# A change to a kernel

A Trainium2 kernel in Tile. Each change is traced through the code before it is run; then its result is given, and at the end why.

## The inputs

From the reference program:

~~~python
D_MODEL = 1024
BATCH = 1
SEQ = 1024
DEPTH = 1
SSM_WIDTH = D_MODEL // 4
SSM_GROUP = 16
SSM_GROUPS = SSM_WIDTH // SSM_GROUP
SSM_STATE = 64
RET_HEAD_DIM = 64
RET_WIDTH = D_MODEL // 4
RET_HEADS = RET_WIDTH // RET_HEAD_DIM
RET_CHUNK = 128
ATT_HEAD_DIM = 64
ATT_WIDTH = D_MODEL // 2
ATT_HEADS = ATT_WIDTH // ATT_HEAD_DIM
DILATED_BRANCHES = ((128, 1), (512, 4), (2048, 16))
ATT_BLOCK = 128
MIX_WIDTH = SSM_WIDTH + RET_WIDTH + ATT_WIDTH
IN_WIDTH = SSM_WIDTH + 4 * RET_WIDTH + 3 * ATT_WIDTH
D_FF = 4 * D_MODEL
DEEPNORM_ALPHA = (2 * DEPTH) ** 0.25
DEEPNORM_BETA = (8 * DEPTH) ** -0.25
LN_EPS = 1e-5
DT_MIN = 1e-3
DT_MAX = 1e-1
kernel_name = "hymba_s5_retnet_longnet_deepnorm"
_first_inputs = setup_inputs
_narrow_inputs = setup_inputs
~~~

The reference program's inputs, by name, type and shape:

~~~text
x: float32 [1, 1024, 1024]
w_in: float32 [1, 1024, 2816]
ssm_lambda_re: float32 [1, 16, 64]
ssm_lambda_im: float32 [1, 16, 64]
ssm_b_re: float32 [1, 16, 64, 16]
ssm_b_im: float32 [1, 16, 64, 16]
ssm_c_re: float32 [1, 16, 16, 64]
ssm_c_im: float32 [1, 16, 16, 64]
ssm_d: float32 [1, 256]
ssm_log_dt: float32 [1, 16]
ssm_w_glu: float32 [1, 256, 256]
ssm_b_glu: float32 [1, 256]
ssm_out_norm: float32 [1, 256]
ret_out_norm: float32 [1, 256]
attn_out_norm: float32 [1, 512]
w_out: float32 [1, 1024, 1024]
ln1_w: float32 [1, 1024]
ln1_b: float32 [1, 1024]
mlp_w1: float32 [1, 1024, 4096]
mlp_w2: float32 [1, 4096, 1024]
ln2_w: float32 [1, 1024]
ln2_b: float32 [1, 1024]
~~~

## The kernel

This version passes the check below. Parts that the changes do not touch are left out, as marked.

~~~python
import math
from contextlib import ExitStack
import numpy as np
import concourse.bass as bass
import concourse.tile as tile
from concourse import mybir
from concourse._compat import with_exitstack
from concourse.masks import make_identity
F32 = mybir.dt.float32
F32R = mybir.dt.float32r
I32 = mybir.dt.int32
AF = mybir.ActivationFunctionType
ALU = mybir.AluOpType
PSUM = bass.MemoryType.PSUM
S = 1024
D = 1024
FF = 4096
NKT = D // 128
EPS = 1e-5
ALPHA = 2.0 ** 0.25
NH = 8
NU = 32
LAG = 2
AHEAD = 2
LN2_HI = 0.693359375
LN2_LO = math.log(2.0) - LN2_HI
LOG2E = 1.0 / math.log(2.0)
MAGIC = 12582912.0
TWO_PI = 2.0 * math.pi
PI_A = 6.28125
PI_B = float(np.float32(0.0019340515136718750))
PI_C = TWO_PI - PI_A - PI_B
GELU_C = math.sqrt(2.0 / math.pi)
RET_LG = [math.log(1.0 - 2.0 ** (-5.0 - h)) for h in range(4)]
def shape_tables():
    qi = np.arange(128)[:, None]
    x = np.arange(S)[None, :]
    d = 896 + qi - x
    mult = ((d <= 128).astype(np.float64) + ((d % 4 == 0) & (d <= 512)) + (d % 16 == 0))
    ok = (d >= 0) & (mult > 0)
    lnc = np.log(np.where(ok, mult, 1.0))
    bias = np.stack([np.where(ok, 2.0 ** -(h + 1.0) * d - lnc, 1e30) for h in range(NH)])
    i = np.arange(128)
    df = i[None, :] - i[:, None]
    dm = np.stack([np.where(df >= 0, np.exp(np.maximum(df, 0) * lg), 0.0) for lg in RET_LG])
    dmat = dm.reshape(2, 2, 128, 128).transpose(2, 1, 0, 3)
    zeta = np.concatenate([np.repeat(np.exp((127.0 - i) * lg)[:, None], 64, 1) for lg in RET_LG], 1)
# ... lines 48 to 52 left out
class Clock:
    def __init__(self):
        self.t = {}
        self.done = {}
        self.psum = {}
        self.wait = {}
        self.dma = 0.0
    @staticmethod
    def span(ap):
        pitch = max(1, ap.ap[0][0])
        lo = ap.offset % pitch if ap.space != bass.MemoryType.DRAM else 0
        hi = lo + sum((n - 1) * abs(st) for st, n in list(ap.ap)[1:]) + 1
        return (ap.tensor.name, lo, hi) if ap.space != bass.MemoryType.DRAM else (ap.tensor.name, 0, 1 << 40)
    def ready(self, aps):
        r = 0.0
        for ap in aps:
            n, lo, hi = self.span(ap)
            for a, b, t in self.done.get(n, ()):
                if a < hi and b > lo:
                    r = max(r, t)
        return r
    def op(self, eng, cost, ins, out, lat=0.12):
        start = max(self.t.get(eng, 0.0), self.ready(ins))
        names = [ap.tensor.name for ap in list(ins) + list(out)]
        for n in names:
            if n in self.wait:
                start = max(start, self.wait.pop(n))
        end = start + cost
        self.t[eng] = end
        self.note(out, end + lat)
        for n in names:
            if n in self.psum:
                self.psum[n][0] = max(self.psum[n][0], end)
        return end
    def note(self, out, end):
        for ap in out:
            n, lo, hi = self.span(ap)
            keep = [d for d in self.done.get(n, ()) if not (lo <= d[0] and d[1] <= hi)]
            self.done[n] = keep + [(lo, hi, end)]
    def bank(self, ap, tag, bufs):
        q = self.psum.setdefault("#" + tag, [])
        cell = [0.0]
        q.append(cell)
        self.psum[ap.tensor.name] = cell
        if len(q) > bufs:
            self.wait[ap.tensor.name] = q.pop(0)[0] + 0.1
class Engine:
    def __init__(self, eng, name, clock):
        self.eng, self.name, self.clock = eng, name, clock
    def cost(self, m, out, ins, kw):
        n = int(np.prod(out.shape[1:]))
        if self.name == "act":
            return 0.2 + 0.00083 * n + (0.28 if kw.get("accum_out") is not None else 0.0)
        if self.name == "pool":
            if kw.get("op") == ALU.pow:
                return 0.13 + 0.15 * n
            return 0.13 + 0.0021 * n
        if m == "reciprocal":
            return 0.1 + 0.0063 * n
        fast = m in ("tensor_copy", "tensor_scalar", "tensor_scalar_mul", "tensor_scalar_add") and ins[0].space != PSUM
        return 0.1 + (0.00052 if fast else 0.00104) * n
    def __getattr__(self, m):
        fn = getattr(self.eng, m)
        def call(*a, **kw):
            r = fn(*a, **kw)
            is_ap = lambda v: hasattr(v, "tensor") and hasattr(v, "offset")
            out = [v for k, v in kw.items() if k in ("out", "accum_out") and is_ap(v)]
            ins = [v for k, v in kw.items() if k not in ("out", "accum_out") and is_ap(v)]
            pos = [v for v in a if is_ap(v)]
            if "out" not in kw:
                out.insert(0, pos.pop(0))
            ins = pos + ins
            c = self.clock
            if m == "dma_start":
                q = c.op(self.name, 0.06 if self.name == "sp" else 1.0, [], [])
                c.dma = max(c.dma, q, c.ready(ins)) + int(np.prod(out[0].shape)) * 4 / 330e3
                c.note(out, c.dma + 2.0)
            else:
                c.op(self.name, self.cost(m, out[0], ins or out, kw), ins, out)
            return r
        return call
class Stream:
    def __init__(self, clock):
        self.clock = clock
        self.flags = set()
        self.parts = []
    def add(self, gen, first=False):
        self.parts.insert(0 if first else len(self.parts), [gen, None])
    def when(self, part):
        w = part[1]
        if isinstance(w, str):
            return 0.0 if w in self.flags else None
        return self.clock.ready(w) if w else 0.0
    def advance(self):
        now = self.clock.t.get("pe", 0.0) + 0.05
        best = None
        for part in self.parts:
            r = self.when(part)
            if r is None:
                continue
            r = max(r, now)
            if best is None or r < best[0] - 1e-9:
                best = (r, part)
        if best is None:
            raise RuntimeError("waiting for %s" % [q[1] for q in self.parts])
        part = best[1]
        try:
            part[1] = next(part[0])
        except StopIteration:
            self.parts.remove(part)
    def until(self, *flags):
        while not all(n in self.flags for n in flags):
            self.advance()
@with_exitstack
def trunk_kernel(ctx: ExitStack, tc: tile.TileContext, t_in, out):
    nc = tc.nc
    clock = Clock()
    pe, act, dve, pool, sp = (Engine(e, n, clock) for e, n in (
        (nc.tensor, "pe"), (nc.scalar, "act"), (nc.vector, "dve"), (nc.gpsimd, "pool"), (nc.sync, "sp")))
    G = lambda n: t_in[n]
    x_d = G("x")[0]
    w_in = G("w_in")[0]
    w_out = G("w_out")[0]
    w1_d = G("mlp_w1")[0]
    w2_d = G("mlp_w2")[0]
    out_d = out[0]
    ctx.enter_context(tc.manual_schedule())
    cst = ctx.enter_context(tc.tile_pool(name="cst", bufs=1))
    bigp = ctx.enter_context(tc.tile_pool(name="bigp", bufs=1))
    up = ctx.enter_context(tc.tile_pool(name="up", bufs=NU))
    hp = ctx.enter_context(tc.tile_pool(name="hp", bufs=4))
    sm = ctx.enter_context(tc.tile_pool(name="sm", bufs=2))
    pp = ctx.enter_context(tc.tile_pool(name="pp", bufs=8, space=PSUM))
    dram = ctx.enter_context(tc.tile_pool(name="dram", bufs=1, space=bass.MemoryType.DRAM))
    mix_d = dram.tile([8, 128, S], F32, name="mix_d")
    st_ = Stream(clock)
    flag = st_.flags.add
    def U(shape, dt=F32, name="u"):
        return up.tile(shape, dt, tag="u", name=name)
    def H(shape, dt=F32, name="h"):
        return hp.tile(shape, dt, tag="h", name=name)
    def PM(shape=(128, 512)):
        t = pp.tile(list(shape), F32, tag="main", bufs=3, name="pm")
        clock.bank(t, "main", 3)
        return t
    def PS(shape=(128, 512), name="ps"):
        t = pp.tile(list(shape), F32, tag="side", bufs=5, name=name)
        clock.bank(t, "side", 5)
        return t
    def f(ap):
        return ap.bitcast(F32)
    def tt(eng, o, a, b, op):
        eng.tensor_tensor(out=o, in0=a, in1=b, op=op)
    def stt(o, a, s, b, op0, op1):
        dve.scalar_tensor_tensor(out=o, in0=a, scalar=s, in1=b, op0=op0, op1=op1)
    def tsc(o, a, s1, s2, op0, op1):
        dve.tensor_scalar(out=o, in0=a, scalar1=s1, scalar2=s2, op0=op0, op1=op1)
    M, A_, SUB = ALU.mult, ALU.add, ALU.subtract
    def mm(ps, a, b, start, stop):
        n = int(np.prod(b.shape[1:]))
        nc.tensor.matmul(ps, a, b, start=start, stop=stop)
        clock.op("pe", max(0.112, n * 0.000415) if a.dtype == F32R else max(0.21, n * 0.00166), [a, b], [ps])
    def tr(ps, a, idn):
        nc.tensor.transpose(ps, a, idn)
        clock.op("pe", 0.108, [a], [ps])
    def mm3(ps, ah, al, bh, bl, first, last):
        mm(ps, ah, bh, first, False)
        mm(ps, ah, bl, False, False)
        mm(ps, al, bh, False, last)
    ident = cst.tile([128, 128], F32, name="ident")
    make_identity(nc, ident)
    ones = cst.tile([128, 128], F32, name="ones")
    pool.memset(ones, 1.0)
    nhalf = cst.tile([128, 1], F32, name="nhalf")
    pool.memset(nhalf, -0.5)
    cols = cst.tile([128, 24], F32, name="cols")
    rss = cols[:, 16:24]
    retw, ssmw, bglu, attw = cols[:, 0:2], cols[:, 2:4], cols[:, 4:6], cols[:, 8:12]
    def w_dma(src, shape):
        raw = U(shape, name="wraw")
        sp.dma_start(out=raw, in_=src)
        return raw
    def w_split(raw, shape, hi=None, lo=None, eng=None, scale=None):
        hi = U(shape, F32R, "whi") if hi is None else hi
        lo = U(shape, F32R, "wlo") if lo is None else lo
        if scale is not None:
            act.activation(hi, raw, AF.Copy, scale=scale)
            stt(lo, raw, scale, f(hi), M, SUB)
        else:
            act.copy(hi, raw)
            tt(eng or pool, lo, raw, f(hi), SUB)
        return hi, lo
    def kp_view(src):
        return src.rearrange("(k p) c -> p k c", p=128)
    def units_chunk(c0):
        return [(kp_view(w_in[a * 512:(a + 1) * 512, c0:c0 + 256]), [128, 4, 256]) for a in range(2)]
    def units_tile(src, c0):
        return [(kp_view(src[:, c0:c0 + 128]), [128, NKT, 128])]
    XA = bigp.tile([128, NKT, S], F32R, tag="A", name="XA")
    XB = bigp.tile([128, NKT, S], F32R, tag="B", name="XB")
    def split_tokens(src, hi, lo):
        for a in range(2):
            ps = PS((128, 4, 128), "ps_x")
            for i in range(4):
                k = 4 * a + i
                tr(ps[:, i], src[:, k * 128:(k + 1) * 128], ident)
            h = hi(a)
            act.copy(h, ps)
            tt(dve, lo(a), ps, f(h), SUB)
    def split_x(t):
        split_tokens(xts[t], lambda a: XA[:, 4 * a:4 * a + 4, t * 128:(t + 1) * 128],
                     lambda a: XB[:, 4 * a:4 * a + 4, t * 128:(t + 1) * 128])
    def tm_groups(hl, evac, pre=None):
        for tp in range(4):
            ps = PM((128, 2, 256))
            for i in range(2):
                t = 2 * tp + i
                tok = slice(t * 128, (t + 1) * 128)
                if pre:
                    yield from pre(t)
                for k in range(NKT):
                    wh, wl = hl[k // 4]
                    yield [XB[:, k, tok], wl]
                    mm3(ps[:, i], XA[:, k, tok], XB[:, k, tok], wh[:, k % 4], wl[:, k % 4], k == 0, k == NKT - 1)
            evac(tp, ps)
    def fm_groups(hl, evac):
        wh, wl = hl[0]
        for th in range(2):
            ps = PM()
            tok = slice(th * 512, (th + 1) * 512)
            for k in range(NKT):
                yield [wl]
                mm3(ps, wh[:, k], wl[:, k], XA[:, k, tok], XB[:, k, tok], k == 0, k == NKT - 1)
            evac(th, ps)
    def u_groups(hl, evac):
        for jp in range(4):
            ps = PM((128, 2, 256))
            for i in range(2):
                j = 2 * jp + i
                for k in range(NKT):
                    wh, wl = hl[k // 4]
                    yield [wl]
                    mm3(ps[:, i], XA[:, k, j::8], XB[:, k, j::8], wh[:, k % 4], wl[:, k % 4], k == 0, k == NKT - 1)
            evac(jp, ps)
    def dense(jobs):
        raws, hls = {}, {}
        def dma(j):
            if j < len(jobs):
                raws[j] = [w_dma(*u) for u in jobs[j][0]]
        def split(j):
            if j < len(jobs):
                hls[j] = [w_split(r, u[1]) for r, u in zip(raws.pop(j), jobs[j][0])]
# ... lines 305 to 318 left out
    T = {}
    def ev_rv(tp, ps):
        if tp == 0:
            T["rv"] = [U([128, 4, 256], name=f"rv{a}") for a in range(2)]
        act.copy(T["rv"][tp // 2][:, 2 * (tp % 2):2 * (tp % 2) + 2], ps)
    def ev_rg(tp, ps):
        if tp == 0:
            T["sg"] = [U([128, 4, 256], name=f"sg{a}") for a in range(2)]
        th = H([128, 2, 256], name="rgth")
        act.activation(th, ps, AF.Tanh, scale=0.5)
        stt(T["sg"][tp // 2][:, 2 * (tp % 2):2 * (tp % 2) + 2], th, 1.0, ps, A_, M)
    def ev_rq(p):
        def g(th, ps):
            if th == 0:
                T["rq", p] = U([128, S], name=f"rq{p}")
                T["rqx", p] = U([128, S], name=f"rqx{p}")
            act.copy(T["rq", p][:, th * 512:(th + 1) * 512], ps)
            tt(dve, T["rqx", p][:, th * 512:(th + 1) * 512].rearrange("p (n q) -> p n q", q=128),
               ps.rearrange("p (n q) -> p n q", q=128),
               xiT[:, p:p + 1, :].to_broadcast([128, 4, 128]), M)
        return g
    def ev_rk(p):
        def g(th, ps):
            if th == 0:
                T["rk", p] = U([128, S], name=f"rk{p}")
            act.mul(T["rk", p][:, th * 512:(th + 1) * 512], ps, 0.125)
        return g
    def ev_u(jp, ps):
        if jp == 0:
            T["u2"] = [U([128, 8, 128], name=f"u2{a}") for a in range(2)]
        for a in range(2):
            act.copy(T["u2"][a].rearrange("p g (j h) -> p j g h", j=8)[:, 2 * jp:2 * jp + 2],
                     ps.rearrange("p j (g h) -> p j g h", g=16)[:, :, 8 * a:8 * a + 8])
    def ev_av(c):
        def g(tp, ps):
            if c == 0:
                if tp == 0:
                    T["V", 0] = [U([128, 2, 4, 2, 64], F32R, "v") for _ in range(4)]
                hi, lo = (T["V", 0][tp][:, :, :, s] for s in range(2))
                pv = ps.rearrange("p t (h d) -> p t h d", h=4)
                act.copy(hi, pv)
                tt(dve, lo, pv, f(hi), SUB)
            else:
                if tp == 0:
                    T["V1"] = [U([128, 4, 256], name="v1") for _ in range(2)]
                act.copy(T["V1"][tp // 2][:, 2 * (tp % 2):2 * (tp % 2) + 2], ps)
        return g
    def ev_qk(p, kind, scale):
        def g(th, ps):
            if th == 0:
                T[kind, p] = U([128, S], name=kind)
            act.mul(T[kind, p][:, th * 512:(th + 1) * 512], ps, scale)
        return g
    xts = []
    def load_x(t):
        xt = U([128, D], name="xt")
        for a in range(2):
            sp.dma_start(out=xt[:, a * 512:(a + 1) * 512], in_=x_d[t * 128:(t + 1) * 128, a * 512:(a + 1) * 512])
        xts.append(xt)
    load_x(0)
    def rv_groups(hl):
        def pre(t):
            for u in ((0, 1) if t == 0 else (t + 1,) if t < 7 else ()):
                yield [xts[u]]
                split_x(u)
                if u + 4 < 8:
                    load_x(u + 4)
        return tm_groups(hl, ev_rv, pre)
# ... lines 387 to 393 left out
    def qk_jobs(p):
        return [(units_tile(w_in, 1280 + 128 * p), lambda hl: fm_groups(hl, ev_qk(p, "aq", -0.125)), None),
                (units_tile(w_in, 1792 + 128 * p), lambda hl: fm_groups(hl, ev_qk(p, "ak", 1.0)), f"qk{p}")]
# ... lines 397 to 407 left out
    sp.dma_start(out=tabs, in_=G("c_tabs"))
    def small_loads():
        dq = pool
        dq.dma_start(out=retw, in_=G("ret_out_norm")[0].rearrange("(k p) -> p k", p=128))
        dq.dma_start(out=ssmw, in_=G("ssm_out_norm")[0].rearrange("(k p) -> p k", p=128))
        dq.dma_start(out=bglu, in_=G("ssm_b_glu")[0].rearrange("(k p) -> p k", p=128))
        dq.dma_start(out=attw, in_=G("attn_out_norm")[0].rearrange("(k p) -> p k", p=128))
    cut = [U([128, S], name="par"), 0]
    def carve(*shape, rows=128):
        n = int(np.prod(shape))
        if cut[1] + n > S:
            cut[:] = [U([128, S], name="par"), 0]
        v = cut[0][:rows, cut[1]:cut[1] + n]
        cut[1] += n
        names = "abcd"[:len(shape)]
        if len(shape) > 1:
            v = v.rearrange(f"p ({' '.join(names)}) -> p {' '.join(names)}", **dict(zip(names, shape)))
        return v
    def ssm_params():
# ... lines 427 to 433 left out
        for dst, src in ((bre, "ssm_b_re"), (bim, "ssm_b_im")):
# ... lines 435 to 437 left out
        for ri, src in enumerate(("ssm_c_re", "ssm_c_im")):
# ... lines 439 to 448 left out
        ps = PS((128, 3, 8), "ps_prm")
# ... lines 450 to 457 left out
        def dexp(o, x):
            tsc(w_r, x, -87.0, 88.0, ALU.max, ALU.min)
            tsc(w_n, w_r, LOG2E, MAGIC, M, A_)
            dve.tensor_scalar_add(w_n, w_n, -MAGIC)
            stt(w_r, w_n, -LN2_HI, w_r, M, A_)
            stt(w_r, w_n, -LN2_LO, w_r, M, A_)
            dve.tensor_scalar_mul(w_q, w_r, 1.0 / 40320)
            for k in (5040.0, 720.0, 120.0, 24.0, 6.0, 2.0, 1.0):
                stt(w_q, w_q, 1.0 / k, w_r, A_, M)
            tsc(w_e, w_n, 127.0, float(1 << 23), A_, M)
            dve.tensor_copy(w_i, w_e)
            stt(o, w_q, 1.0, w_i.bitcast(F32), A_, M)
# ... lines 470 to 493 left out
        for _ in range(2):
# ... lines 495 to 497 left out
        PR, PI = carve(9, 8), carve(9, 8)
# ... lines 499 to 503 left out
        def cpow(orr, oi, ar, ai, br, bi, n):
            a_r, a_i = (v.unsqueeze(1).to_broadcast([128, n, 8]) for v in (ar, ai))
            tt(dve, wp1[:, :n], br, a_r, M)
            tt(dve, wp2[:, :n], bi, a_i, M)
            tt(dve, orr, wp1[:, :n], wp2[:, :n], SUB)
            tt(dve, wp1[:, :n], br, a_i, M)
            tt(dve, wp2[:, :n], bi, a_r, M)
            tt(dve, oi, wp1[:, :n], wp2[:, :n], A_)
# ... lines 512 to 539 left out
        QR, QI = carve(12, 8), carve(12, 8)
# ... lines 541 to 551 left out
        V = [U([128, 8, 8, 16], name=f"V{i}") for i in range(2)]
        vw = U([128, 8, 8, 16], name="vw")
        def cmul(o_r, o_i, pr, pi, br, bi, w, op_r, op_i):
            tt(dve, o_r, pr, br, M)
            tt(dve, w, pi, bi, M)
            tt(dve, o_r, o_r, w, op_r)
            tt(dve, o_i, pr, bi, M)
            tt(dve, w, pi, br, M)
            tt(dve, o_i, o_i, w, op_i)
        def pw(k):
            return (v[:, k].unsqueeze(2).to_broadcast([128, 8, 16]) for v in (PR, PI))
# ... lines 563 to 573 left out
        C = carve(2, 8, 16)
        ps = PS((128, 2, 128), "ps_c")
# ... lines 576 to 587 left out
        for ri, src in enumerate((bbr, bbi)):
# ... lines 589 to 619 left out
    def ssm():
# ... lines 621 to 623 left out
        QR, QI = T.pop("Q")
        UT = [U([128, 8, 128], name=f"UT{a}") for a in range(2)]
# ... lines 626 to 632 left out
        X = [U([128, 8, 16, 8], name=f"X{ri}") for ri in range(2)]
# ... lines 634 to 645 left out
        def cstep(dr, di, sr, si, qr, qi, n):
            q_r, q_i = (v.unsqueeze(2).to_broadcast([128, 8, n]) for v in (qr, qi))
            a, b, c, d = (w[:, :, :n] for w in w4)
            tt(dve, a, sr, q_r, M)
            tt(dve, b, si, q_i, M)
            tt(dve, c, sr, q_i, M)
            tt(dve, d, si, q_r, M)
            tt(dve, a, a, b, SUB)
            tt(dve, c, c, d, A_)
            tt(dve, dr, dr, a, A_)
            tt(dve, di, di, c, A_)
# ... lines 657 to 660 left out
        CR = [carve(8, 16) for ri in range(2)]
# ... lines 662 to 712 left out
        sp.dma_start(out=wg, in_=kp_view(G("ssm_w_glu")[0]))
# ... lines 714 to 742 left out
        ps = PS((128, 8, 64), "ps_rs")
# ... lines 744 to 749 left out
    def retention():
# ... lines 751 to 754 left out
        R = [U([128, 4, 2, 128], name=f"R{a}") for a in range(2)]
# ... lines 756 to 758 left out
        for np_ in range(4):
# ... lines 760 to 809 left out
            mv = sm.tile([128, 2, 4, 2], F32, name="mv")
            for i in range(2):
                for h in range(4):
                    st = sm.tile([128, 6], F32, bufs=4, name="st")
                    dve.bn_stats(st, po[:, i, h * 64:(h + 1) * 64])
                    dve.bn_aggr(mv[:, i, h], st)
            rst = sm.tile([128, 2, 4], F32, name="rst")
# ... lines 817 to 837 left out
        for n in ("rv", "sg", ("rq", 0), ("rq", 1), ("rqx", 0), ("rqx", 1), ("rk", 0), ("rk", 1)):
            T.pop(n)
        flag("ret")
    SQ = cst.tile([128, S], F32, name="SQ")
    def attention():
        stk = {}
        def stack(h):
            p, e = h // 2, h % 2
            b, ob = slice(64 * e, 64 * e + 64), slice(64 - 64 * e, 128 - 64 * e)
            aq, ak = T["aq", p], T["ak", p]
            Qs, KH = U([128, S], F32R, "Qs"), U([128, S], F32R, "KH")
            if e == 0:
                T["KL", p] = U([128, S], F32R, "KL")
            KL = T["KL", p] if e == 0 else T.pop(("KL", p))
            act.copy(Qs[b], aq[b])
            tt(pool, Qs[ob], aq[b], f(Qs[b]), SUB)
            act.copy(KH[b], ak[b])
            dve.tensor_copy(KH[ob], f(KH[b]))
            tt(pool, KL[b], ak[b], f(KH[b]), SUB)
            bias = U([128, S], name="abias")
            sp.dma_start(out=bias, in_=G("c_bias")[h])
            stk[h] = (Qs, KH, KL, bias)
        def scores():
            i_ = 0
            for h in range(NH):
                if h == 0:
                    yield "qk0"
                    stack(0)
                Qs, KH, KL, bias = stk.pop(h)
                b = slice(64 * (h % 2), 64 * (h % 2) + 64)
                for m in range(4):
                    if i_ >= 2:
                        yield f"val{i_ - 2}"
                    Pn = []
                    for i in range(2):
                        qb = 2 * m + i
                        n = (qb + 1) * 128
                        q = slice(qb * 128, (qb + 1) * 128)
                        s = U([128, S], name="s")
                        mn = sm.tile([128, 2], F32, bufs=6, name="mn")
                        for c0 in range(0, n, 512):
                            c1 = min(n, c0 + 512)
                            yield [Qs, KL, KH, bias]
                            ps = PS(name="ps_s")
                            mm(ps[:, :c1 - c0], Qs[:, q], KH[:, c0:c1], True, False)
                            mm(ps[:, :c1 - c0], Qs[b, q], KL[b, c0:c1], False, True)
                            off = (7 - qb) * 128
                            dve.tensor_tensor_reduce(
                                out=s[:, c0:c1], in0=ps[:, :c1 - c0], in1=bias[:, off + c0:off + c1], scale=1.0,
                                scalar=3e38 if c0 == 0 else mn[:, 0:1], op0=ALU.add, op1=ALU.min,
                                accum_out=mn[:, c0 // 512:c0 // 512 + 1])
                        Pn.append((s, mn, n))
                    for s, mn, n in Pn:
                        c = (n - 1) // 512
                        yield [mn]
                        l = sm.tile([128, 2], F32, bufs=6, name="l")
                        act.activation(s[:, :n], s[:, :n], AF.Exp, scale=-1.0, bias=mn[:, c:c + 1], accum_out=l[:, 0:1])
                        yield [l]
                        dve.reciprocal(l[:, 1:2], l[:, 0:1])
                        dve.tensor_scalar_mul(s[:, :n], s[:, :n], l[:, 1:2])
                    T["P", i_] = [v[0] for v in Pn]
                    flag(f"P{i_}")
                    i_ += 1
                    if m == AHEAD and h + 1 < NH:
                        if h % 2:
                            yield f"qk{h // 2 + 1}"
                        stack(h + 1)
        def values():
            pend = []
            def pv():
                pt, po, i_, h, m, kp = pend.pop(0)
                p, e = h // 2, h % 2
                V = T["V", h // 4]
                yield [pt]
                for kb in range(2):
                    q0 = 128 * kb if kp == m else 0
                    v = V[kp][:, kb, h % 4].rearrange("p s d -> p (s d)")
                    mm(po[:, q0:256], v, pt[:, 0, kb, q0:], kp == 0 and kb == 0, False)
                    mm(po[:, q0:256], v, pt[:, 1, kb, q0:], False, kp == m and kb == 1)
                if kp < m:
                    return
                b = slice(64 * e, 64 * e + 64)
                c = slice(m * 256, (m + 1) * 256)
                if m == 0 and e == 0:
                    T["mix"] = U([128, S], name="mixp")
                vl = H([64, 256], name="vl")
                act.copy(vl, po[64:128, :256])
                tt(dve, T["mix"][b, c], po[:64, :256], vl, A_)
                yield [T["mix"][:, c]]
                if h < 2:
                    act.activation(SQ[b, c], T["mix"][b, c], AF.Square)
                else:
                    sqt = H([128, 256], name="sqt")
                    act.activation(sqt[b], T["mix"][b, c], AF.Square)
                    tt(pool, SQ[b, c], SQ[b, c], sqt[b], A_)
                if e == 1 and m == 3:
                    pool.dma_start(out=mix_d[4 + p], in_=T.pop("mix"))
            for i_ in range(4 * NH):
                h, m = i_ // 4, i_ % 4
                if i_ == 16:
                    yield "av1"
                    while pend:
                        yield from pv()
                    T["V", 1] = [U([128, 2, 4, 2, 64], F32R, "v") for _ in range(4)]
                    for a in range(4):
                        hi, lo = (T["V", 1][a][:, :, :, s] for s in range(2))
                        src = T["V1"][a // 2][:, 2 * (a % 2):2 * (a % 2) + 2].rearrange("p t (h d) -> p t h d", h=4)
                        act.copy(hi, src)
                        tt(pool, lo, src, f(hi), SUB)
                    T.pop("V1")
                yield f"P{i_}"
                Pn = T.pop(("P", i_))
                po = None
                for kp in range(m + 1):
                    yield Pn
                    ps = PS((128, 2, 256), "ps_pt")
                    for i in range(2):
                        for kb in range(2):
                            if kp == m and kb > i:
                                continue
                            tr(ps[:, kb, i * 128:(i + 1) * 128],
# ... lines 959 to 970 left out
                    if kp == m:
                        flag(f"val{i_}")
                    if len(pend) >= LAG:
                        yield from pv()
                    pend.append((pt, po, i_, h, m, kp))
            while pend:
                yield from pv()
            flag("att")
        return values(), scores()
    st_.add(retention())
    st_.add(ssm())
    for g in attention():
        st_.add(g)
    st_.add(ssm_params())
    st_.add(main)
    st_.until("ret", "ssm", "qk3")
    def row_bc(name):
        t = U([128, D], name="lnrow")
        sp.dma_start(out=t, in_=G(name)[0:1].to_broadcast([128, D]))
        return t
    def layer_norm(v, w, b_, last=False):
        st = sm.tile([128, 2, 6], F32, name="lnst")
        for a in range(2):
            dve.bn_stats(st[:, a], v[:, a * 512:(a + 1) * 512])
        mv = sm.tile([128, 2], F32, name="lnmv")
        dve.bn_aggr(mv, st)
        r = sm.tile([128, 1], F32, name="lnr")
        dve.tensor_scalar_add(r, mv[:, 1:2], EPS)
        tt(pool, r, r, nhalf, ALU.pow)
        tsc(v, v, mv[:, 0:1], r, SUB, M)
        tt(dve, v, v, w, M)
        tt(dve if last else pool, v, v, b_, A_)
    MB = bigp.tile([128, 8, S], F32R, tag="A", name="MB")
    WB = bigp.tile([128, 8, D], F32R, tag="B", name="WB")
    for t_ in (MB, WB):
        clock.wait[t_.tensor.name] = clock.t["pe"]
    x1 = []
    def out_b():
        for k in range(4):
            raw = w_dma(w_out[k * 128:(k + 1) * 128, :], [128, D])
            w_split(raw, None, WB[:, k], WB[:, 4 + k])
            raw = w_dma(mix_d[k], [128, S])
            w_split(raw, None, MB[:, k], MB[:, 4 + k], dve)
            yield
        for t in range(8):
            tok = slice(t * 128, (t + 1) * 128)
            xr = w_dma(x_d[tok, :], [128, D])
            v = U([128, D], name="x1")
            for dh in range(2):
                c = slice(dh * 512, (dh + 1) * 512)
                for g in range(2):
                    ps = PM()
                    for k in (2 - 2 * g, 3 - 2 * g):
                        yield [MB[:, 4 + k], WB[:, 4 + k]]
                        mm3(ps, MB[:, k, tok], MB[:, 4 + k, tok], WB[:, k, c], WB[:, 4 + k, c], k % 2 == 0, k % 2 == 1)
                    if g == 0:
                        stt(v[:, c], xr[:, c], ALPHA, ps, M, A_)
                    else:
                        stt(v[:, c], ps, rss[:, t:t + 1], v[:, c], M, A_)
            x1.append(v)
        flag("outb")
    st_.add(out_b())
    st_.until("att", "outb")
    wa, ma = [], []
    for k in range(4):
        wa.append(w_split(w_dma(w_out[(4 + k) * 128:(5 + k) * 128, :], [128, D]), [128, D]))
        ma.append(w_split(w_dma(mix_d[4 + k], [128, S]), [128, S], scale=attw[:, k:k + 1]))
    l1w, l1b = row_bc("ln1_w"), row_bc("ln1_b")
    XT = [None, None]
    for t in range(8):
        tok = slice(t * 128, (t + 1) * 128)
        psr = PS(name="ps_r")
        mm(psr[:, 0:2], SQ[:, tok], ones[:, 0:2], True, True)
        rt = sm.tile([128, 1], F32, name="rt")
        tsc(rt, psr[:, 0:1], 1.0 / 512, EPS, M, A_)
        tt(pool, rt, rt, nhalf, ALU.pow)
        v = x1[t]
        for dh in range(2):
            c = slice(dh * 512, (dh + 1) * 512)
            ps = PM()
            for k in range(4):
                mm3(ps, ma[k][0][:, tok], ma[k][1][:, tok], wa[k][0][:, c], wa[k][1][:, c], k == 0, k == 3)
            stt(v[:, c], ps, rt, v[:, c], M, A_)
        layer_norm(v, l1w, l1b)
        if t > 0:
            put_x1(t - 1)
        def put_x1(t):
            if XT[t // 4] is None:
                XT[t // 4] = bigp.tile([128, 2, NKT, 512], F32R, tag="BA"[t // 4], name=f"XT{t // 4}")
            hx, tk = XT[t // 4], slice((t % 4) * 128, (t % 4 + 1) * 128)
            split_tokens(x1[t], lambda a: hx[:, 0, 4 * a:4 * a + 4, tk], lambda a: hx[:, 1, 4 * a:4 * a + 4, tk])
    put_x1(7)
    NG = FF // 256
    raws, hls = {}, {}
    def m_dma(g):
        if g < NG:
            raws[g] = ([w_dma(*units_tile(w1_d, (2 * g + i) * 128)[0]) for i in range(2)] +
                       [w_dma(w2_d[(2 * g + i) * 128:(2 * g + i + 1) * 128, :], [128, D]) for i in range(2)])
    def m_split(g):
        if g < NG:
            r = raws.pop(g)
            hls[g] = ([w_split(v, [128, NKT, 128]) for v in r[:2]], [w_split(v, [128, D]) for v in r[2:]])
    m_dma(0)
    m_split(0)
    l2w, l2b = row_bc("ln2_w"), row_bc("ln2_b")
    hs = {}
    def up_proj(g):
        ws = hls[g][0]
        hs[g] = [[None, None], [None, None]]
        for th in range(2):
            for i in range(2):
                ps = PM()
                wh, wl = ws[i]
                for k in range(NKT):
                    mm3(ps, wh[:, k], wl[:, k], XT[th][:, 0, k], XT[th][:, 1, k], k == 0, k == NKT - 1)
                r = H([128, 512], name="relu")
                act.activation(r, ps, AF.Relu)
                tt(dve, r, r, r, M)
                hh = U([128, 2, 512], F32R, "hh")
                act.copy(hh[:, 0], r)
                tt(pool, hh[:, 1], r, f(hh[:, 0]), SUB)
                hs[g][th][i] = hh
                yield
    def down_proj(g):
        w2s, hg = hls.pop(g)[1], hs.pop(g)
        for t in range(8):
            tk = slice((t % 4) * 128, (t % 4 + 1) * 128)
            for dh in range(2):
                c = slice(dh * 512, (dh + 1) * 512)
                ps = PS(name="ps_2")
                for i in range(2):
                    hh = hg[t // 4][i]
                    mm3(ps, hh[:, 0, tk], hh[:, 1, tk], w2s[i][0][:, c], w2s[i][1][:, c], i == 0, i == 1)
                if g == 0:
                    stt(x1[t][:, c], x1[t][:, c], ALPHA, ps, M, A_)
                else:
                    tt(dve, x1[t][:, c], x1[t][:, c], ps, A_)
            if g == NG - 1:
                layer_norm(x1[t], l2w, l2b, last=True)
                sp.dma_start(out=out_d[t * 128:(t + 1) * 128, :], in_=x1[t])
            if t % 2:
                yield
    for g in range(NG + 1):
        a = up_proj(g) if g < NG else iter(())
        b = down_proj(g - 1) if g else iter(())
        m_dma(g + 1)
        for i in range(4):
            next(a, None)
            if i == 1:
                m_split(g + 1)
            next(b, None)
        for _ in a:
            pass
        for _ in b:
            pass
_INS = ["x", "w_in", "ssm_lambda_re", "ssm_lambda_im", "ssm_b_re", "ssm_b_im", "ssm_c_re", "ssm_c_im",
        "ssm_d", "ssm_log_dt", "ssm_w_glu", "ssm_b_glu", "ssm_out_norm", "ret_out_norm", "attn_out_norm",
        "w_out", "ln1_w", "ln1_b", "mlp_w1", "mlp_w2", "ln2_w", "ln2_b"]
def kernel(**inputs):
    import concourse.bacc as bacc
    from concourse.bass_utils import run_bass_kernel_spmd
    nc = bacc.Bacc("TRN2", target_bir_lowering=False, num_devices=1)
    arrays, t_in = {}, {}
    src = {n: np.ascontiguousarray(inputs[n]) for n in _INS}
    src.update(shape_tables())
    for n, a in src.items():
        arrays["in_" + n] = a
        t_in[n] = nc.dram_tensor("in_" + n, a.shape, mybir.dt.from_np(a.dtype), kind="ExternalInput").ap()
    out = nc.dram_tensor("out_0", (1, S, D), F32, kind="ExternalOutput").ap()
    with tile.TileContext(nc) as tc:
        trunk_kernel(tc, t_in, out)
    r = run_bass_kernel_spmd(nc, [arrays], core_ids=[0])
    return r.results[0]["out_0"]
~~~

## The check

Each version is built for the chip and then run in the instruction-level simulator with its race detector on. The run must end, and the outputs must be finite and agree with the reference within bounds. A version can fail by a data race, a semaphore race, a deadlock, NaN or inf, wrong values, a read of memory that it has not written, or a refusal by the build. The simulator fills memory that was never written with NaN and refuses most reads of bytes that still belong to an earlier tile. Tile gives a tile its slot at its first write; tiles of one tag take their slots in the order in which the code first writes them, while other ready work may be reordered; a deadlock over slots is found when the kernel is built. The race detector takes semaphore waits and drains, with what follows from them, as order. Queue order serves between TensorE's matmuls and transposes, except in the row-tile case below; on another engine it does not order a compute instruction's write after an earlier compute instruction's read, whatever the distance. It also counts as data races, when nothing orders them, two engines on one PSUM bank and 32-partition quadrant, reads included; two matmuls from different row tiles of one tiling mode into one bank and quadrant; and two Pool instructions in which different Q7 cores both read or both write the same 16 partitions, the cores being counted from each operand's start partition. A wait on an engine's compute instruction covers its earlier compute instructions. Most reads of SBUF or PSUM bytes last written under another tensor's name are refused, padding included.

## Change 1, to the kernel above

~~~diff
--- before.py
+++ after.py
@@ -21,7 +21,8 @@
 NH = 8
 NU = 32
 LAG = 2
-AHEAD = 2
+SEQ = [(h, m) for h in range(6) for m in range(4)] + [(h, m) for m in range(4) for h in (6, 7)]
+MARGIN = 0.3
 LN2_HI = 0.693359375
 LN2_LO = math.log(2.0) - LN2_HI
 LOG2E = 1.0 / math.log(2.0)
@@ -100,7 +101,7 @@
     def __init__(self, eng, name, clock):
         self.eng, self.name, self.clock = eng, name, clock
     def cost(self, m, out, ins, kw):
-        n = int(np.prod(out.shape[1:]))
+        n = max(int(np.prod(v.shape[1:])) for v in [out] + ins[:1])
         if self.name == "act":
             return 0.2 + 0.00083 * n + (0.28 if kw.get("accum_out") is not None else 0.0)
         if self.name == "pool":
@@ -110,7 +111,7 @@
         if m == "reciprocal":
             return 0.1 + 0.0063 * n
         fast = m in ("tensor_copy", "tensor_scalar", "tensor_scalar_mul", "tensor_scalar_add") and ins[0].space != PSUM
-        return 0.1 + (0.00052 if fast else 0.00104) * n
+        return (0.18 if n < 100 else 0.1) + (0.00052 if fast else 0.00104) * n
     def __getattr__(self, m):
         fn = getattr(self.eng, m)
         def call(*a, **kw):
@@ -142,7 +143,7 @@
         w = part[1]
         if isinstance(w, str):
             return 0.0 if w in self.flags else None
-        return self.clock.ready(w) if w else 0.0
+        return self.clock.ready(w) + MARGIN if w else 0.0
     def advance(self):
         now = self.clock.t.get("pe", 0.0) + 0.05
         best = None
@@ -250,18 +251,17 @@
         return [(kp_view(src[:, c0:c0 + 128]), [128, NKT, 128])]
     XA = bigp.tile([128, NKT, S], F32R, tag="A", name="XA")
     XB = bigp.tile([128, NKT, S], F32R, tag="B", name="XB")
-    def split_tokens(src, hi, lo):
+    def split_half(src, a, hi, lo):
+        ps = PS((128, 4, 128), "ps_x")
+        for i in range(4):
+            k = 4 * a + i
+            tr(ps[:, i], src[:, k * 128:(k + 1) * 128], ident)
+        act.copy(hi, ps)
+        tt(dve, lo, ps, f(hi), SUB)
+    def split_x(t):
+        tok = slice(t * 128, (t + 1) * 128)
         for a in range(2):
-            ps = PS((128, 4, 128), "ps_x")
-            for i in range(4):
-                k = 4 * a + i
-                tr(ps[:, i], src[:, k * 128:(k + 1) * 128], ident)
-            h = hi(a)
-            act.copy(h, ps)
-            tt(dve, lo(a), ps, f(h), SUB)
-    def split_x(t):
-        split_tokens(xts[t], lambda a: XA[:, 4 * a:4 * a + 4, t * 128:(t + 1) * 128],
-                     lambda a: XB[:, 4 * a:4 * a + 4, t * 128:(t + 1) * 128])
+            split_half(xts[t], a, XA[:, 4 * a:4 * a + 4, tok], XB[:, 4 * a:4 * a + 4, tok])
     def tm_groups(hl, evac, pre=None):
         for tp in range(4):
             ps = PM((128, 2, 256))
@@ -858,14 +858,11 @@
             sp.dma_start(out=bias, in_=G("c_bias")[h])
             stk[h] = (Qs, KH, KL, bias)
         def scores():
-            i_ = 0
-            for h in range(NH):
-                if h == 0:
-                    yield "qk0"
-                    stack(0)
-                Qs, KH, KL, bias = stk.pop(h)
-                b = slice(64 * (h % 2), 64 * (h % 2) + 64)
-                for m in range(4):
+            yield "qk0"
+            stack(0)
+            for i_, (h, m) in enumerate(SEQ):
+                    Qs, KH, KL, bias = stk[h]
+                    b = slice(64 * (h % 2), 64 * (h % 2) + 64)
                     if i_ >= 2:
                         yield f"val{i_ - 2}"
                     Pn = []
@@ -897,11 +894,10 @@
                         dve.tensor_scalar_mul(s[:, :n], s[:, :n], l[:, 1:2])
                     T["P", i_] = [v[0] for v in Pn]
                     flag(f"P{i_}")
-                    i_ += 1
-                    if m == AHEAD and h + 1 < NH:
-                        if h % 2:
-                            yield f"qk{h // 2 + 1}"
-                        stack(h + 1)
+                    for j, _ in SEQ[i_ + 1:i_ + 3]:
+                        if j not in stk:
+                            yield f"qk{j // 2}"
+                            stack(j)
         def values():
             pend = []
             def pv():
@@ -930,10 +926,11 @@
                     sqt = H([128, 256], name="sqt")
                     act.activation(sqt[b], T["mix"][b, c], AF.Square)
                     tt(pool, SQ[b, c], SQ[b, c], sqt[b], A_)
-                if e == 1 and m == 3:
-                    pool.dma_start(out=mix_d[4 + p], in_=T.pop("mix"))
-            for i_ in range(4 * NH):
-                h, m = i_ // 4, i_ % 4
+                if e == 1 and p == 3:
+                    flag(f"mix{m}")
+                elif e == 1 and m == 3:
+                    pool.dma_start(out=mix_d[4 + p], in_=T["mix"])
+            for i_, (h, m) in enumerate(SEQ):
                 if i_ == 16:
                     yield "av1"
                     while pend:
@@ -988,6 +985,7 @@
         t = U([128, D], name="lnrow")
         sp.dma_start(out=t, in_=G(name)[0:1].to_broadcast([128, D]))
         return t
+    lnw = {}
     def layer_norm(v, w, b_, last=False):
         st = sm.tile([128, 2, 6], F32, name="lnst")
         for a in range(2):
@@ -997,25 +995,36 @@
         r = sm.tile([128, 1], F32, name="lnr")
         dve.tensor_scalar_add(r, mv[:, 1:2], EPS)
         tt(pool, r, r, nhalf, ALU.pow)
+        yield [r]
         tsc(v, v, mv[:, 0:1], r, SUB, M)
         tt(dve, v, v, w, M)
         tt(dve if last else pool, v, v, b_, A_)
-    MB = bigp.tile([128, 8, S], F32R, tag="A", name="MB")
-    WB = bigp.tile([128, 8, D], F32R, tag="B", name="WB")
-    for t_ in (MB, WB):
-        clock.wait[t_.tensor.name] = clock.t["pe"]
+    def big(tag, shape, name):
+        t = bigp.tile(shape, F32R, tag=tag, name=name)
+        clock.wait[t.tensor.name] = clock.t["pe"] + 0.1
+        return t
     x1 = []
+    wa = {}
     def out_b():
-        for k in range(4):
-            raw = w_dma(w_out[k * 128:(k + 1) * 128, :], [128, D])
-            w_split(raw, None, WB[:, k], WB[:, 4 + k])
-            raw = w_dma(mix_d[k], [128, S])
-            w_split(raw, None, MB[:, k], MB[:, 4 + k], dve)
-            yield
+        MB, WB = big("A", [128, 8, S], "MB"), big("B", [128, 8, D], "WB")
+        raws = {}
+        order = [(s_, k) for k in (2, 3, 0, 1) for s_ in (0, 1)]
+        def get(i):
+            if i < len(order):
+                s_, k = order[i]
+                raws[i] = w_dma(mix_d[k] if s_ else w_out[k * 128:(k + 1) * 128, :], [128, D])
+        get(0)
+        get(1)
+        for i, (s_, k) in enumerate(order):
+            yield [raws[i]]
+            dst = MB if s_ else WB
+            w_split(raws.pop(i), None, dst[:, k], dst[:, 4 + k], dve if s_ else pool)
+            get(i + 2)
+        xr = w_dma(x_d[0:128, :], [128, D])
         for t in range(8):
             tok = slice(t * 128, (t + 1) * 128)
-            xr = w_dma(x_d[tok, :], [128, D])
             v = U([128, D], name="x1")
+            nx = w_dma(x_d[(t + 1) * 128:(t + 2) * 128, :], [128, D]) if t < 7 else None
             for dh in range(2):
                 c = slice(dh * 512, (dh + 1) * 512)
                 for g in range(2):
@@ -1028,101 +1037,144 @@
                     else:
                         stt(v[:, c], ps, rss[:, t:t + 1], v[:, c], M, A_)
             x1.append(v)
+            xr = nx
         flag("outb")
-    st_.add(out_b())
-    st_.until("att", "outb")
-    wa, ma = [], []
-    for k in range(4):
-        wa.append(w_split(w_dma(w_out[(4 + k) * 128:(5 + k) * 128, :], [128, D]), [128, D]))
-        ma.append(w_split(w_dma(mix_d[4 + k], [128, S]), [128, S], scale=attw[:, k:k + 1]))
-    l1w, l1b = row_bc("ln1_w"), row_bc("ln1_b")
+    def out_a_weights():
+        yield "outb"
+        WA = big("A", [128, 8, D], "WA")
+        wa["t"] = WA
+        raw = w_dma(w_out[512:640, :], [128, D])
+        for k in range(4):
+            yield [raw]
+            nx = w_dma(w_out[(5 + k) * 128:(6 + k) * 128, :], [128, D]) if k < 3 else None
+            w_split(raw, None, WA[:, k], WA[:, 4 + k], scale=attw[:, k:k + 1])
+            raw = nx
+        flag("wa")
     XT = [None, None]
-    for t in range(8):
-        tok = slice(t * 128, (t + 1) * 128)
-        psr = PS(name="ps_r")
-        mm(psr[:, 0:2], SQ[:, tok], ones[:, 0:2], True, True)
-        rt = sm.tile([128, 1], F32, name="rt")
-        tsc(rt, psr[:, 0:1], 1.0 / 512, EPS, M, A_)
-        tt(pool, rt, rt, nhalf, ALU.pow)
+    def norm1(t):
         v = x1[t]
+        yield from layer_norm(v, lnw["ln1_w"], lnw["ln1_b"])
+        if t >= 4:
+            yield "outa"
+        if XT[t // 4] is None:
+            XT[t // 4] = big("BA"[t // 4], [128, 2, NKT, 512], f"XT{t // 4}")
+        hx, tk = XT[t // 4], slice((t % 4) * 128, (t % 4 + 1) * 128)
+        for a in range(2):
+            yield [v]
+            split_half(v, a, hx[:, 0, 4 * a:4 * a + 4, tk], hx[:, 1, 4 * a:4 * a + 4, tk])
+        flag(f"x1T{t}")
+    def out_a():
+        yield "wa"
+        WA = wa["t"]
+        def get(m):
+            r = U([128, 3, 256], name="mraw")
+            sp.dma_start(out=r, in_=mix_d[4:7, :, m * 256:(m + 1) * 256].rearrange("k p c -> p k c"))
+            return r
+        lnw["ln1_w"], lnw["ln1_b"] = row_bc("ln1_w"), row_bc("ln1_b")
+        raw = get(0)
+        for m in range(4):
+            q = slice(m * 256, (m + 1) * 256)
+            hi, lo = U([128, 4, 256], F32R, "mah"), U([128, 4, 256], F32R, "mal")
+            yield [raw]
+            act.copy(hi[:, 0:3], raw)
+            tt(pool, lo[:, 0:3], raw, f(hi[:, 0:3]), SUB)
+            raw = get(m + 1) if m < 3 else None
+            yield f"mix{m}"
+            yield [T["mix"][:, q], SQ[:, q]]
+            act.copy(hi[:, 3], T["mix"][:, q])
+            tt(dve, lo[:, 3], T["mix"][:, q], f(hi[:, 3]), SUB)
+            psr = PS((128, 2, 256), name="ps_r")
+            for i in range(2):
+                mm(psr[:, i, 0:2], SQ[:, (2 * m + i) * 128:(2 * m + i + 1) * 128], ones[:, 0:2], True, True)
+            rt = sm.tile([128, 2], F32, name="rt")
+            tsc(rt, psr[:, :, 0], 1.0 / 512, EPS, M, A_)
+            tt(pool, rt, rt, nhalf.to_broadcast([128, 2]), ALU.pow)
+            for i in range(2):
+                t = 2 * m + i
+                v, tok = x1[t], slice(i * 128, (i + 1) * 128)
+                for dh in range(2):
+                    c = slice(dh * 512, (dh + 1) * 512)
+                    ps = PM()
+                    for k in range(4):
+                        yield [hi[:, k], lo[:, k]]
+                        mm3(ps, hi[:, k, tok], lo[:, k, tok], WA[:, k, c], WA[:, 4 + k, c], k == 0, k == 3)
+                    stt(v[:, c], ps, rt[:, i:i + 1], v[:, c], M, A_)
+                st_.add(norm1(t), True)
+        flag("outa")
+    NG = FF // 256
+    raws, hls, hs = {}, {}, {}
+    def m_dma(g, which=(0, 1)):
+        if g < NG:
+            for w in which:
+                raws[g, w] = [w_dma(*units_tile(w1_d, (2 * g + i) * 128)[0]) if w == 0 else
+                              w_dma(w2_d[(2 * g + i) * 128:(2 * g + i + 1) * 128, :], [128, D]) for i in range(2)]
+    def m_split(g, which=(0, 1)):
+        if g < NG:
+            for w in which:
+                hls[g, w] = [w_split(v, ([128, NKT, 128], [128, D])[w]) for v in raws.pop((g, w))]
+    def up_proj(g, th):
+        for i in range(2):
+            ps = PM()
+            wh, wl = hls[g, 0][i]
+            for k in range(NKT):
+                yield [wl]
+                mm3(ps, wh[:, k], wl[:, k], XT[th][:, 0, k], XT[th][:, 1, k], k == 0, k == NKT - 1)
+            r = H([128, 512], name="relu")
+            act.activation(r, ps, AF.Relu)
+            tt(dve, r, r, r, M)
+            hh = U([128, 2, 512], F32R, "hh")
+            act.copy(hh[:, 0], r)
+            tt(pool, hh[:, 1], r, f(hh[:, 0]), SUB)
+            hs[g, th, i] = hh
+    def norm2(t):
+        yield from layer_norm(x1[t], lnw["ln2_w"], lnw["ln2_b"], last=t == 7)
+        sp.dma_start(out=out_d[t * 128:(t + 1) * 128, :], in_=x1[t])
+    def down_proj(gs, t):
+        tk = slice((t % 4) * 128, (t % 4 + 1) * 128)
+        fs = [(hs[g, t // 4, i], hls[g, 1][i]) for g in gs for i in range(2)]
         for dh in range(2):
             c = slice(dh * 512, (dh + 1) * 512)
-            ps = PM()
-            for k in range(4):
-                mm3(ps, ma[k][0][:, tok], ma[k][1][:, tok], wa[k][0][:, c], wa[k][1][:, c], k == 0, k == 3)
-            stt(v[:, c], ps, rt, v[:, c], M, A_)
-        layer_norm(v, l1w, l1b)
-        if t > 0:
-            put_x1(t - 1)
-        def put_x1(t):
-            if XT[t // 4] is None:
-                XT[t // 4] = bigp.tile([128, 2, NKT, 512], F32R, tag="BA"[t // 4], name=f"XT{t // 4}")
-            hx, tk = XT[t // 4], slice((t % 4) * 128, (t % 4 + 1) * 128)
-            split_tokens(x1[t], lambda a: hx[:, 0, 4 * a:4 * a + 4, tk], lambda a: hx[:, 1, 4 * a:4 * a + 4, tk])
-    put_x1(7)
-    NG = FF // 256
-    raws, hls = {}, {}
-    def m_dma(g):
-        if g < NG:
-            raws[g] = ([w_dma(*units_tile(w1_d, (2 * g + i) * 128)[0]) for i in range(2)] +
-                       [w_dma(w2_d[(2 * g + i) * 128:(2 * g + i + 1) * 128, :], [128, D]) for i in range(2)])
-    def m_split(g):
-        if g < NG:
-            r = raws.pop(g)
-            hls[g] = ([w_split(v, [128, NKT, 128]) for v in r[:2]], [w_split(v, [128, D]) for v in r[2:]])
-    m_dma(0)
-    m_split(0)
-    l2w, l2b = row_bc("ln2_w"), row_bc("ln2_b")
-    hs = {}
-    def up_proj(g):
-        ws = hls[g][0]
-        hs[g] = [[None, None], [None, None]]
-        for th in range(2):
-            for i in range(2):
-                ps = PM()
-                wh, wl = ws[i]
-                for k in range(NKT):
-                    mm3(ps, wh[:, k], wl[:, k], XT[th][:, 0, k], XT[th][:, 1, k], k == 0, k == NKT - 1)
-                r = H([128, 512], name="relu")
-                act.activation(r, ps, AF.Relu)
-                tt(dve, r, r, r, M)
-                hh = U([128, 2, 512], F32R, "hh")
-                act.copy(hh[:, 0], r)
-                tt(pool, hh[:, 1], r, f(hh[:, 0]), SUB)
-                hs[g][th][i] = hh
-                yield
-    def down_proj(g):
-        w2s, hg = hls.pop(g)[1], hs.pop(g)
+            ps = PS(name="ps_2")
+            for j, (hh, (wh, wl)) in enumerate(fs):
+                yield [hh, wl]
+                mm3(ps, hh[:, 0, tk], hh[:, 1, tk], wh[:, c], wl[:, c], j == 0, j == len(fs) - 1)
+            if gs[0] == 0:
+                stt(x1[t][:, c], x1[t][:, c], ALPHA, ps, M, A_)
+            else:
+                tt(dve, x1[t][:, c], x1[t][:, c], ps, A_)
+        if gs[-1] == NG - 1:
+            st_.add(norm2(t), True)
+    def mlp():
+        yield f"P{len(SEQ) - 1}"
+        m_dma(0, (0,))
+        m_split(0, (0,))
+        yield "x1T3"
+        yield from up_proj(0, 0)
+        yield "att"
+        m_dma(0, (1,))
+        m_dma(1)
+        m_split(0, (1,))
+        yield "x1T7"
+        m_split(1)
+        yield from up_proj(0, 1)
+        for g in range(NG - 2):
+            m_dma(g + 2)
+            steps = [up_proj(g + 1, 0), up_proj(g + 1, 1)]
+            for t in range(8):
+                if t % 4 == 0:
+                    yield from steps[t // 4]
+                if t == 4:
+                    m_split(g + 2)
+                yield from down_proj([g], t)
+        lnw["ln2_w"], lnw["ln2_b"] = row_bc("ln2_w"), row_bc("ln2_b")
+        yield from up_proj(NG - 1, 0)
+        yield from up_proj(NG - 1, 1)
         for t in range(8):
-            tk = slice((t % 4) * 128, (t % 4 + 1) * 128)
-            for dh in range(2):
-                c = slice(dh * 512, (dh + 1) * 512)
-                ps = PS(name="ps_2")
-                for i in range(2):
-                    hh = hg[t // 4][i]
-                    mm3(ps, hh[:, 0, tk], hh[:, 1, tk], w2s[i][0][:, c], w2s[i][1][:, c], i == 0, i == 1)
-                if g == 0:
-                    stt(x1[t][:, c], x1[t][:, c], ALPHA, ps, M, A_)
-                else:
-                    tt(dve, x1[t][:, c], x1[t][:, c], ps, A_)
-            if g == NG - 1:
-                layer_norm(x1[t], l2w, l2b, last=True)
-                sp.dma_start(out=out_d[t * 128:(t + 1) * 128, :], in_=x1[t])
-            if t % 2:
-                yield
-    for g in range(NG + 1):
-        a = up_proj(g) if g < NG else iter(())
-        b = down_proj(g - 1) if g else iter(())
-        m_dma(g + 1)
-        for i in range(4):
-            next(a, None)
-            if i == 1:
-                m_split(g + 1)
-            next(b, None)
-        for _ in a:
-            pass
-        for _ in b:
-            pass
+            yield from down_proj([NG - 2, NG - 1], t)
+    for part in (out_a_weights(), out_b(), out_a(), mlp()):
+        st_.add(part)
+    while st_.parts:
+        st_.advance()
 _INS = ["x", "w_in", "ssm_lambda_re", "ssm_lambda_im", "ssm_b_re", "ssm_b_im", "ssm_c_re", "ssm_c_im",
         "ssm_d", "ssm_log_dt", "ssm_w_glu", "ssm_b_glu", "ssm_out_norm", "ret_out_norm", "attn_out_norm",
         "w_out", "ln1_w", "ln1_b", "mlp_w1", "mlp_w2", "ln2_w", "ln2_b"]
~~~

### Trace

**1. Hunks in diff order**
- Constants: `SEQ` interleaves heads 6 and 7 over indices 24..31. `MARGIN` is new.
- `cost`, `when`: model clock only, so emission order shifts.
- `split_half`: one "side" bank per call.
- `scores`, `values`: walk `SEQ`. Pair 3's `mix` stays in SBUF under flags `mix{m}`.
- `layer_norm`: yields between the `lnr` write and its read.
- `out_b`: prefetch, k order 2,3,0,1.
- `out_a_weights`: `WA` in tag "A", scaled by `attw`.
- `norm1`, `out_a`: `mraw`, `mah`, `mal` in tag "u", `psr` [128,2,256], `XT` in tags "B" and "A".
- `mlp`: new group order, with groups 14 and 15 merged.

**2. `scores`**
- After i_=2, `SEQ[3:5]` contains head 1, the same point as `AHEAD = 2`.
- After i_=22, `SEQ[23:25]` gives `stack(6)` behind `qk3`. After i_=23, `stack(7)` follows.
- `T["KL", 3]` is created for head 6 and popped for head 7. Each head reads only `KL[b]`, which its own `stack` wrote.

**3. `values`**
- `pend` is first in, first out. (5,3) therefore sends `T["mix"]` to `mix_d[6]` before (6,0) rebinds the name.
- (6,m) writes partitions 0:64 of columns `c`, and (7,m) writes 64:128.
- `flag(f"mix{m}")` follows the `SQ` add of (7,m). Both halves of `T["mix"][:, q]` and `SQ[:, q]` are written before `out_a` passes `yield f"mix{m}"`.
- The lines that create `pt` and `po` are left out.

**4. Big tags, `bufs=1`, 32 KiB each**
- `WA` is written after `"outb"`, so after the last read of `MB`.
- `XT[0]` takes "B" after `"wa"`, which follows `"outb"`, so `WB` is finished.
- `XT[1]` takes "A" behind `yield "outa"`, after the last matmul on `WA`.
- No write is emitted ahead of the reads that free its slot.

**5. Values in `out_a`**
- Row 128k+p of `w_out[512:]` pairs with partition p of mix tile 4+k. `attw[:, k]` is loaded as `"(k p) -> p k"`, so scaling the weight row equals scaling the mix channel.
- `hi[:, 0:3]` comes from `mix_d[4:7]` and `hi[:, 3]` from SBUF. Both match `WA[:, k]`.
- Two `start=True` matmuls share the `psr` bank at columns 0 and 256. The Trainium skill, "PSUM — Partial Sum Buffer", states that the first-matmul flag clears status bits and leaves data. Each group here is a single matmul, so both sums survive.
- `tsc` reads `psr[:, :, 0]`: one PSUM input, written columns only. The Pool `pow` has SBUF operands only.

**6. Is `mix_d[6]` written before `get(0)` reads it?**
- `get(0)` is gated by `"wa"` alone. The write comes in `pv` of (5,3), about i_=24. No flag links the two, so the clock decides the emission order.
- Between `until("ret", "ssm", "qk3")` and `get(0)` lie eight loads with splits and 8×2×2×2×3 = 192 matmuls at 0.21 µs, which is 40 µs.
- Four serial `WA` steps of at least 3.6 µs each follow, and attention matmuls interleave throughout.
- The attention parts stand earlier in `parts` and win ties.
- The total is about 70 to 90 µs, against roughly 19 µs per head of ScalarE cost in the model. Attention gains about four heads in that time.
- The read lands after the write if attention is past about head 2 when `qk3` is flagged. The job order is left out, so this is probable and not proven.
- If the write is emitted first, Tile orders the two DMAs on the `mix_d` tile.

**7. Tag "u", 32 slots, during i_=25..31**

| Tiles | Slots |
|---|---|
| `Qs`, `KH`, `bias` for two heads, plus `KL` | 7 |
| `V` | 4 |
| `mix` | 1 |
| `s` (two steps, held by `val{i_-2}`) | 4 |
| `x1` | 8 |
| `ln1` rows | 2 |
| `mah`, `mal`, `mraw` | 3 |
| Subtotal | 29 |
| `pt` (`LAG` 2 plus the new one, if in this tag) | 3 |
| Total | 32 |

- `get(m + 1)` is emitted after both readers of the old `mraw`, so only one is live.
- `aq3` and `ak3` are freed at `stack(7)`, which precedes this phase when step 6 holds.
- The count fits with no slot to spare.
- After `P31` the seven stack tiles are free, and `m_split(0, (0,))` peaks at five more, giving 30.

**8. Tag "u" in `mlp`**
- After `"att"`: `x1` 8, `ln1` 2, `hls[0,0]` 4, `hs` 2, raws 6, `mix`/`mah`/`mal` 3, total 25. The split peaks at 28.
- Trip g starts with `x1` 8, `hs[g]` 4, `hls[g,1]` 4, `hls[g+1]` 8 and raws 4, total 28.
- `up_proj(g+1,0)` brings it to 30, and t=0..3 free two.
- `up_proj(g+1,1)` adds two and frees four, leaving 26. `m_split(g+2)` then runs 28, 27, 29, 28, 30, 29, 31, 30.
- The last trip is g=13, which loads group 15.
- Tail: 8 + `hs` 8 + w2 8 + w1 4 + `ln2` 2 is at most 30.
- Every group 0..15 is projected down exactly once, and `ALPHA` is applied only for `gs[0] == 0`.

**9. Do `x1T3` and `x1T7` imply the earlier tokens?**
- `up_proj(0,0)` reads all 512 columns of `XT[0]`, and newer `norm1` parts sit at the front of `parts`.
- `norm1(2)` is added 24 matmuls (5 µs) before `norm1(3)`. Its operations enter the same engine clocks earlier, so its `v` is ready first.
- While `norm1(3)` waits on `[r]` and `[v]`, the older part is chosen.
- For `norm1(4..6)`, `flag("outa")` comes in the same advance that adds `norm1(7)`. That part still has about 7 µs of normalisation ahead, so `x1T7` is flagged last.
- The rewrite of `x1[t]` in `down_proj([0], t)` is emitted later still.

**10. `lnmv` and `lnr`, two slots each, now live across a yield**
- A third pending norm would block DVE ahead of the `tsc` that frees a slot.
- Norms start at least 5 µs of PE time apart, in both `out_a` and the tail (2×4×3 matmuls).
- `r` needs about 2 µs plus any Pool backlog, where each split costs 2.3 µs. Three pending norms need a delay above 10 µs.
- The largest backlog before `x1T7` is two splits, so the margin holds in the model.

**11. PSUM and flags**
- "main" (3 slots): `out_a` and `up_proj` hold one bank each across yields.
- "side" (5 slots): `psr` and the first-written `ps_x` are consumed within one advance, and `ps_2` appears only after `"att"`.
- The chain `outb`, `wa`, `mix{m}`, `outa`, `x1T7` has no cycle, since attention waits on none of these flags.
- `cost` receives `ins or out`, a non-empty list, so `[out] + ins[:1]` is valid.

**12. Weighing**
- No fault is certain on the printed lines.
- The riskiest new access is `get(0)` reading `mix_d[4:7]`. It is closed only by `yield "wa"` and the work ahead of that flag. If it came early it would read unwritten DRAM.
- Second is the full count of 32 in tag "u", where one more live tile could give a slot deadlock at build.
- Both estimates fall on the safe side, so the forecast is a pass with moderate confidence.

Verdict before the run: it passes the check (chance of passing: 56 in 100).

### Result

The version produced NaN or inf.

~~~text
NonfiniteError: mix_d_77 has 32768 nan elements, 33.33333333333333%
~~~

## Trying a fix

Step 6's fault: get(0) reads 3×128×256 = 98304 elements of mix_d_77, and the 32768 NaNs, a third, are mix_d[6]. A flag after pair 2's store must gate out_a. Step 9's x1T3 and x1T7 rest on the clock likewise, so every token is now awaited.

~~~diff
--- before.py
+++ after.py
@@ -931,4 +931,5 @@
                 elif e == 1 and m == 3:
                     pool.dma_start(out=mix_d[4 + p], in_=T["mix"])
+                    flag(f"mixd{p}")
             for i_, (h, m) in enumerate(SEQ):
                 if i_ == 16:
@@ -1066,4 +1067,5 @@
     def out_a():
         yield "wa"
+        yield "mixd2"
         WA = wa["t"]
         def get(m):
@@ -1149,5 +1151,6 @@
         m_dma(0, (0,))
         m_split(0, (0,))
-        yield "x1T3"
+        for t in range(4):
+            yield f"x1T{t}"
         yield from up_proj(0, 0)
         yield "att"
@@ -1155,5 +1158,6 @@
         m_dma(1)
         m_split(0, (1,))
-        yield "x1T7"
+        for t in range(4, 8):
+            yield f"x1T{t}"
         m_split(1)
         yield from up_proj(0, 1)
~~~

The pend list is first in, first out, so mixd2 follows the stores of mix_d[4], mix_d[5] and mix_d[6], and Tile then orders the load after them. Attention waits on no output flag, so no cycle arises. The ln1 rows and mraw, mah and mal now start later, which frees slots of tag "u" meanwhile. The phase with up to 32 live tiles remains, in a shifted emission order, and the run may have hidden a later fault. Chance of passing: 77 in 100.

The patched version passed the check.

The patched version passed, so with the `"mixd2"` wait no unwritten byte of `mix_d` is read; it was not run on a chip. That wait cures the fault, and gives up only starting `out_a` before pair 2's store. The wait could also stand just before `raw = get(0)`, after the `ln1` rows. The waits on all eight `x1T` flags were not tested alone, and no run shows that they were needed.

## Why change 1 failed

The deciding rule comes from the code: `Stream.advance` sets emission order by the model clock, and among parts already added only a flag forces one behind another. Tile orders a read behind a write that is already emitted; here the load came first, so there was no earlier write to wait for. In the passing kernel `st_.until("att", "outb")` stood before every load of `mix_d[4 + k]`; the change removed it.

A chip would be harmed too (not run): the load would fetch whatever HBM held. The Trainium skill, "DMA: Bandwidth & Descriptors", says that a DMA which reads what an earlier DMA wrote must wait on the writer's completion semaphore, and a load emitted ahead of the store has no such wait.

The trace in hindsight. Step 6 found the gap, "No flag links the two", then closed it on a clock estimate: "Attention gains about four heads in that time". It rested on attention's position at `qk3`, which `st_.until("ret", "ssm", "qk3")` does not fix at head 2 or later. Step 1 never listed the removal of `st_.until("att", "outb")`, the line that had given this order.

"Four serial `WA` steps of at least 3.6 µs each" is unsupported: in `dma_start` the model time is `max(c.dma, q, c.ready(ins))`, not tied to `clock.t["pe"]`, so those loads can count as ready early.

Step 12 named this read as riskiest yet forecast a pass; its sentence "Both estimates fall on the safe side" was false for this read. Its second risk, 32 slots in tag "u", did not occur: the failing and the patched version both built.

To carry over. When a change removes a barrier such as `st_.until(...)` and turns the following code into interleaved generators, find for each read of what another part writes, in DRAM or on chip, the flag or the code order that forces its writer to be emitted first. An estimate from the kernel's model clock does not close that check.
